# A change to a kernel

A Trainium2 kernel in raw Bass. Each change is traced through the code before it is run; then its result is given, and at the end why.

## The inputs

From the reference program:

~~~python
D_MODEL = 1024
BATCH = 1
SEQ = 512
DEPTH = 2
DEC_BATCH = 8
DEC_SEQ = 8
PAST_LEN = 2048
PAGE_SIZE = 128
N_EVEN = (DEPTH + 1) // 2
N_ODD = DEPTH // 2
ALPHA = (2 * DEPTH) ** 0.25
BETA = (8 * DEPTH) ** -0.25
LN_EPS = 1e-5
RMS_EPS = 1e-6
F32 = jnp.float32
A_WIDTH = D_MODEL // 2
POOL_WINDOWS = (2, 4, 8, 16)
A_GROUPS = len(POOL_WINDOWS)
A_GROUP_DIM = A_WIDTH // A_GROUPS
POOL_BUF = max(POOL_WINDOWS) - 1
B_WIDTH = D_MODEL // 2
B_HEADS = 4
B_HEAD_DIM = B_WIDTH // B_HEADS
CHUNK = 128
EVEN_IN = A_WIDTH + 2 * B_WIDTH
C_WIDTH = D_MODEL // 2
C_HEAD_DIM = 64
C_HEADS = C_WIDTH // C_HEAD_DIM
C_DECAY_LORA = 64
C_ICLR_LORA = 64
C_GATE_LORA = 128
C_COLS = 3 * C_WIDTH + C_DECAY_LORA + C_ICLR_LORA + C_GATE_LORA
RWKV_GN_EPS = 64e-5
D_HEADS = 8
D_NOPE = 64
D_ROPE = 32
D_VDIM = 64
Q_LORA = 256
KV_LORA = 128
D_WIDTH = D_HEADS * D_VDIM
D_COLS = Q_LORA + KV_LORA + D_ROPE
ODD_IN = C_COLS + D_COLS
MLA_SCALE = (D_NOPE + D_ROPE) ** -0.5
ROPE_BASE = 10000.0
~~~

The reference program's inputs, by name, type and shape:

~~~text
x_prompt: float32 [1, 512, 1024]
x_sample: float32 [8, 8, 1024]
state_pool_buf: float32 [1, 8, 15, 512]
state_rwkv: float32 [1, 8, 8, 64, 64]
state_shift: float32 [1, 8, 1, 1792]
cache_ckv: float32 [1, 160, 128, 128]
cache_kpe: float32 [1, 160, 128, 32]
page_table: int32 [8, 16]
ln_g: float32 [2, 2, 1024]
ln_b: float32 [2, 2, 1024]
w_in_even: float32 [1, 1024, 1536]
pool_w: float32 [1, 4, 128, 128]
pool_scale: float32 [1, 512]
sgu_ln_g: float32 [1, 512]
sgu_ln_b: float32 [1, 512]
sgu_w: float32 [1, 4, 128, 128]
sgu_b: float32 [1, 4, 128]
w_out_even: float32 [1, 1024, 1024]
w_in_odd: float32 [1, 1024, 2208]
rwkv_mu: float32 [1, 1792]
rwkv_w0: float32 [1, 512]
rwkv_w2: float32 [1, 64, 512]
rwkv_a0: float32 [1, 512]
rwkv_a2: float32 [1, 64, 512]
rwkv_g2: float32 [1, 128, 512]
rwkv_kk: float32 [1, 512]
rwkv_ka: float32 [1, 512]
rwkv_rk: float32 [1, 512]
rwkv_gn_g: float32 [1, 512]
rwkv_gn_b: float32 [1, 512]
mla_gq: float32 [1, 256]
mla_gkv: float32 [1, 128]
mla_wuq: float32 [1, 256, 768]
mla_wuk: float32 [1, 8, 128, 64]
mla_wuv: float32 [1, 8, 128, 64]
w_out_odd: float32 [1, 1024, 1024]
w_router: float32 [1024, 16]
router_bias: float32 [16]
w_gate: float32 [2, 16, 1024, 256]
w_up: float32 [2, 16, 1024, 256]
w_down: float32 [2, 16, 256, 1024]
~~~

## The kernel

This version passes the check below. Parts that the changes do not touch are left out, as marked.

~~~python
from contextlib import ExitStack
import numpy as np
import concourse.bass as bass
from concourse import mybir
ALU = mybir.AluOpType
ACT = mybir.ActivationFunctionType
AX = mybir.AxisListType
F32 = mybir.dt.float32
P = 128
D_MODEL = 1024
KC = D_MODEL // P
SEQ = 512
DEC_B, DEC_T = 8, 8
NS = DEC_B * DEC_T
T = SEQ + NS
ROWS = [P] * (SEQ // P) + [NS]
NT = len(ROWS)
# ... lines 18 to 33 left out
HD = 64
# ... lines 35 to 38 left out
N_EXP, EPG, NG = 16, 4, 4
# ... lines 40 to 44 left out
BIG = 1e30
SLOT = 2048
NSLOT = 5
def constant_table():
# ... lines 49 to 66 left out
    put("future", np.where(t <= i, 0.0, BIG))
# ... lines 68 to 92 left out
    put("unseen", np.where(seen, 0.0, BIG).reshape(P, -1))
# ... lines 94 to 97 left out
    put("iota", np.tile(np.arange(N_EXP) - float(N_EXP), (P, 1)))
# ... lines 99 to 127 left out
    before = lambda *names: [(name, t - 1, 0) for name in names] if t > 0 else []
    after = lambda *names: halves(t + 1, *names)
# ... lines 130 to 137 left out
    before = lambda *names: [(name, t - 1, 0) for name in names]
# ... lines 139 to 174 left out
FRONT = [("o", 0), ("p", 0), ("o", 1), ("mT", 0), ("p", 1), ("rt", 0), ("o", 2), ("mT", 1), ("p", 2), ("rt", 1),
         ("o", 3), ("mT", 2), ("p", 3), ("rt", 2), ("o", 4), ("p", 4), ("mT", 3), ("pos", 0), ("rt", 3),
         ("mT", 4), ("rt", 4), ("pos", 1)]
EARLY = [("o", 0), ("p", 0), ("o", 1), ("p", 1)]
FRONTS = [FRONT, [("mT", 0), ("o", 2), ("rt", 0)] + FRONT[FRONT.index(("mT", 1)):]]
assert sorted(EARLY + FRONTS[1]) == sorted(FRONT)
BATCHES = [(0, 3), (3, NT)]
C_ORDER = [12, 13, 4, 5, 6, 7, 0, 1, 2, 3, 8, 9, 10, 11]
PREPARE_JOBS = {"c": 2, "decay": 1, "iclr": 2, "norm": 2, "dT": 1, "bonus": 2, "cum": 1}
PREPARE = ([("c", 0), ("rms", 0), ("c", 1), ("ranks", 0), ("rope", 0), ("c", 2), ("iclr", 0), ("iclr", 1), ("decay", 0),
            ("latents", 0), ("c", 3), ("iclr", 2), ("iclr", 3), ("decay", 1), ("decay", 2), ("dT", 0), ("dT", 1), ("dT", 2),
            ("c", 4), ("dT", 3), ("dT", 4), ("decay", 3), ("decay", 4), ("key", 0), ("c", 5), ("key", 1), ("c", 6),
            ("norm", 0), ("key", 2), ("c", 7), ("norm", 1), ("key", 3), ("c", 8), ("norm", 2), ("bon", 0), ("bon", 1),
# ... lines 188 to 191 left out
for layer in range(LAYERS):
# ... lines 193 to 218 left out
def job(name, i=0):
    first, n = JOBS[name]
    assert 0 <= i < n, (name, i)
    return first + i
# ... lines 223 to 238 left out
BLOCKS = []
FIRST_EXPERT_BLOCK = []
BLOCK_AT = {}
def block(key, last_job):
    BLOCK_AT[key] = len(BLOCKS)
    BLOCKS.append((key, last_job))
# ... lines 245 to 248 left out
for layer in range(LAYERS):
    if layer == 1:
        for i, n in enumerate((7, 8, 6, 2, 3, 0, 1, 4, 5)):
            block(("oin", n), job(f"c{C_ORDER.index(2 * n + 1)}", 1) if n < 7 else job(f"dtok{NT - 1}"))
            if i % 3 == 2:
                for _ in range(2):
                    block(("scratch", f"{i}{_}"), None)
# ... lines 256 to 266 left out
LOADED = [n for n, (key, _) in enumerate(BLOCKS) if key[0] != "scratch"]
# ... lines 268 to 279 left out
def pack(spec, width, parts):
    out = np.zeros((P, width), np.float32)
# ... lines 282 to 285 left out
def lay_out(i):
    f = lambda name: np.asarray(i[name])
    rep = lambda a: np.broadcast_to(a.reshape(1, -1), (P, a.size))
# ... lines 289 to 368 left out
def program(nc, A, outs):
    ctx = ExitStack()
    with ctx:
# ... lines 372 to 386 left out
        work = sb("work", WORK)
# ... lines 388 to 436 left out
        logits_ready = sem("logits_ready")
        scores_ready = sem("scores_ready")
# ... lines 439 to 485 left out
        def bank(n, *shape):
            b = banks[n % NBANK]
            if not shape:
                return b[:, :]
            m = int(np.prod(shape))
            names = "abcd"[:len(shape)]
            v = b[:, 0:m]
            if len(shape) > 1:
                v = v.rearrange(f"p ({' '.join(names)}) -> p {' '.join(names)}", **dict(zip(names, shape)))
            return v
# ... lines 496 to 500 left out
        def take(eng, n):
            eng.wait_ge(filled[n % NBANK], n // NBANK + 1)
        def give(ins, n):
            ins.then_inc(emptied[n % NBANK], 1)
        def landed(eng, first, count):
            for n in range(max(first, first + count - NBANK), first + count):
                eng.wait_ge(emptied[n % NBANK], n // NBANK + 1)
# ... lines 508 to 526 left out
        def weights(pe, key):
            n = BLOCK_AT[key]
# ... lines 529 to 533 left out
            def step(ins):
                count[0] += 1
                ins.then_inc(s, 1)
                eng.wait_ge(s, count[0])
# ... lines 538 to 573 left out
        for _ in range(8):
# ... lines 575 to 578 left out
        score, biased, t0, t1, sel, gates, logit, both = g_
# ... lines 580 to 582 left out
        gs, gt, gm = (view(work, o + NT * NG * i, NT, NG) for i in range(3))
        o += 3 * NT * NG
        s1 = view(work, o, NT)
# ... lines 586 to 669 left out
        BG, KG = ([heads(2) for _ in range(2)] for _ in range(2))
        m_ = {k: heads() for k in ("M2", "N4", "M4", "XB", "W", "U", "V", "Q")}
        m_["A"], m_["GV"], m_["N2"], m_["XA"] = AG[:, 0], AG[:, 1], NX[:, 0], NX[:, 1]
        of_tile = [{k: heads() for k in ("Nd", "No", "Md", "G2")} for _ in range(2)]
# ... lines 674 to 679 left out
        E, FT, diag = (by_chunk(heads()) for _ in range(3))
# ... lines 681 to 743 left out
        def _(sp):
# ... lines 745 to 757 left out
            while n < len(BLOCKS):
                key = BLOCKS[n][0]
# ... lines 760 to 766 left out
                if key == ("scratch", 0):
# ... lines 768 to 779 left out
                if key[0] in ("w_gu", "w_down") and n - NSLOT >= FIRST_EXPERT_BLOCK[key[1]]:
                    layer = key[1]
# ... lines 782 to 808 left out
        def _(pool):
            def ln_params(k):
                pool.dma_start(lnp[:, :], A["ln"][k].partition_broadcast(P)).then_inc(ln_loaded, 16)
            def pool_mixture(layer):
                pool.wait_ge(rows_cleared, 16)
                pool.wait_ge(early_rows, layer + 1)
                for tile in range(NT):
                    if tile == BATCHES[1][0]:
# ... lines 817 to 835 left out
            def recurrence():
                pool.wait_ge(scaled_ready, 2 * NT)
                for tile in range(NT):
                    r = ROWS[tile]
                    d = of_tile[tile % 2]
                    for half in range(2):
                        one = c("ident64", r).unsqueeze(1).broadcast_to([r, 4, HD])
                        landed(pool, rec("bA", tile, half), 1)
                        pool.tensor_tensor(d["XA"][0:r, half], one, d["Nd"][0:r, half], ALU.subtract).then_inc(x0_ready, 1)
                    take(pool, rec("kA", tile, 1))
                    for a in (beta, kappa):
                        if tile < SAMPLE:
                            at = a[:, :, tok(tile)].rearrange("p j (c t) -> p j c t", c=2)
                            by = dec[:, :, 2 * tile:2 * tile + 2].unsqueeze(3).broadcast_to([P, 4, 2, CH])
                        else:
                            at = a[:, :, tok(tile)].rearrange("p j (b t) -> p j b t", b=DEC_B)
                            by = decS.unsqueeze(3).broadcast_to([P, 4, DEC_B, DEC_T])
                        pool.tensor_tensor(at, at, by, ALU.mult).then_inc(decayed, 1)
                    if tile < SAMPLE:
                        if tile > 0:
                            landed(pool, rec("EQ", tile - 1, 0), 2)
                        one = c("ident64").unsqueeze(1).unsqueeze(1).broadcast_to([P, 4, 2, HD])
                        by = dec[:, :, 2 * tile:2 * tile + 2].unsqueeze(3).broadcast_to([P, 4, 2, HD])
                        pool.tensor_tensor(diag, one, by, ALU.mult).then_inc(diag_ready, 1)
                    else:
# ... lines 861 to 867 left out
                        by = decS.unsqueeze(3).broadcast_to([P, 4, DEC_B, HD])
# ... lines 869 to 893 left out
            pool.dma_start(xrows[0:N_EXP * P].rearrange("(e p) d -> p e d", p=P), zero.unsqueeze(1).broadcast_to([P, N_EXP, D_MODEL]))\
# ... lines 895 to 918 left out
            kpe_of = kpeT[64:96, 0:SEQ].unsqueeze(1).broadcast_to([D_ROPE, 4, SEQ])
# ... lines 920 to 950 left out
        def _(pe):
# ... lines 952 to 969 left out
            def mixture(layer):
                L = f"{layer}."
                def router_logits(tile):
                    n = job(f"{L}rt{tile}")
# ... lines 974 to 981 left out
                def rows_before(batch):
                    n = job(f"{L}pos{batch}")
                    pos = bank(n, 3, N_EXP)
                    pe.wait_ge(counted, 2 * layer + batch + 1)
                    claim(pe, n)
                    at = work[:, both_at + N_EXP * 3 * batch:both_at + N_EXP * 3 * batch + 3 * N_EXP]
# ... lines 988 to 990 left out
                for kind, at in FRONTS[layer]:
# ... lines 992 to 999 left out
                    elif kind == "rt":
# ... lines 1001 to 1434 left out
            def attention(name, at):
# ... lines 1436 to 1513 left out
                    for b in range(DEC_B):
                        i = pe.matmul(bank(n, 4, NS)[rows[b % 2], b // 2, :], qlatS[:, b].rearrange("p h t -> p (h t)"),
                                      ckvT[:, SEQ:T], start=True, stop=True)
                    done(i, n)
                    claim(pe, n + 1)
                    for b in range(DEC_B):
                        i = pe.matmul(bank(n + 1, 4, NS)[rows[b % 2], b // 2, :], qpeS[0:32, b].rearrange("p h t -> p (h t)"),
                                      kpeT[0:32, SEQ:T], start=True, stop=True, tile_position=(0, HD * (b % 2)))
                    done(i, n + 1)
                elif name == "Sb":
                    for b in (2 * at, 2 * at + 1):
                        pe.wait_ge(keys_loaded[b % NPGB], 16 * (b // NPGB + 1))
                    for half in range(2):
                        for g in (2 * half, 2 * half + 1):
                            claim(pe, n + g)
                            for s, b in enumerate((2 * at, 2 * at + 1)):
                                pe.matmul(bank(n + g)[rows[s], :], qlatS[:, b].rearrange("p h t -> p (h t)"),
                                          kt[b % NPGB][:, 4 * g:4 * g + 4, :], start=True, stop=False)
                        for g in (2 * half, 2 * half + 1):
                            of = slice(32 * g, 32 * g + 32)
                            for s, b in enumerate((2 * at, 2 * at + 1)):
                                i = pe.matmul(bank(n + g)[rows[s], :], qpeS[of, b].rearrange("p h t -> p (h t)"),
                                              kr[b % NPGB][of, :], start=False, stop=True, tile_position=(32 * g, HD * s))
                            done(i, n + g)
                elif name == "Tb":
                    before = job(f"Sb{at}")
                    landed(pe, before, 4)
                    for g in range(5):
                        claim(pe, n + g)
                        for k in range(4 if g < 4 else 0):
                            i = pe.transpose(bank(n + g, 4, P)[:, k, :], sS[:, g, P * k:P * k + P], ident)
                        if g == 4:
                            i = pe.transpose(bank(n + g)[0:NS, 0:P], sOwn, ident)
                        done(i, n + g)
                elif name == "Ob":
                    landed(pe, job(f"Tb{at}"), 5)
                    for b in (2 * at, 2 * at + 1):
                        pe.wait_ge(values_loaded[b % NPGB], 16 * (b // NPGB + 1))
                    claim(pe, n)
                    for k in range(NPG):
                        for s, b in enumerate((2 * at, 2 * at + 1)):
                            pe.matmul(bank(n)[rows[s], 0:P], pTs[:, k, rows[s]], kv[b % NPGB][:, k, :],
                                      start=(k == 0), stop=False)
                    for s in range(2):
                        i = pe.matmul(bank(n)[rows[s], 0:P], pTo[0:NS, rows[s]], ckv[0:NS, NT - 1, :], start=False, stop=True)
                    done(i, n)
                elif name == "oT":
                    landed(pe, job(f"Ob{at}"), 1)
                    claim(pe, n)
                    done(pe.transpose(bank(n)[:, 0:P], oS, ident), n)
                elif name == "1.o":
                    for u in range(N_UNIT if at == 0 else 0):
                        landed(pe, job(f"O{u}"), 1)
                    half_output(1, 0, at)
                elif name == "1.p":
                    half_output(1, 1, at)
                elif name == "ydS":
                    for k in range(DEC_B // 2):
                        landed(pe, job(f"oT{k}"), 1)
                    claim(pe, n)
                    for h in range(NH):
                        i = pe.matmul(bank(n)[rows[h % 2], NS * (h // 2):NS * (h // 2) + NS], wuv[:, HD * h:HD * h + HD],
                                      oTs[:, h].rearrange("p b t -> p (b t)"), start=True, stop=True)
                    done(i, n)
                else:
                    assert False, name
            if LAYERS > 1:
                odd()
                mixture(1)
        @block.scalar
        def _(act):
            step = stepper(act, act_step)
            def copy_xT(name, tile):
                for g in range(2):
                    n = job(name, g)
                    take(act, n)
                    give(act.copy(xT[:, 4 * g:4 * g + 4, tok(tile)], bank(n, 4, P)[:, :, 0:ROWS[tile]]), n)
            def norm(k, tile):
                r = ROWS[tile]
                act.wait_ge(ln_var, NT * k + tile + 1)
# ... lines 1594 to 1601 stand in the diff
                    if (layer, tile) != (1, 0):
                        norm(2 * layer, tile)
                    if tile == 3:
                        router_scores(layer, 0)
                    copy_xT(f"{L}mT{tile}", tile)
                router_scores(layer, 1)
                act.wait_ge(ln_done, (2 * layer + 1) * NT)
                for tile in range(NT):
                    r = ROWS[tile]
                    act.activation(acc[0:r, tile, :], x[0:r, tile, :], ACT.Copy, scale=ALPHA).then_inc(acc_and_gates, 1)
                flag = is_crowded(act, layer)
                with act.If(flag > 0):
                    act.wait_ge(scattered[layer], 32 * NT)
                    for e in range(N_EXP):
                        for m in range(2):
                            for s, (a, nn) in enumerate(SPLITS):
                                n = job(f"{L}e{e}", 4 * m + 2 * s)
                                take(act, n)
                                give(act.activation(hg[:, e % 2, m, a:a + nn], bank(n)[:, 0:nn], ACT.Silu), n)
                    if layer == LAYERS - 1:
                        for tile in range(NT):
                            norm(2 * layer + 1, tile)
                with act.Else():
                    def load_rows(e):
                        act.dma_start(xg[:, e % NXG, :], xrows[P * e:P * e + P, :]).then_inc(xg_loaded[layer][e % NXG], 16)
                    def store_rows(e):
                        landed(act, ejob(layer, e, "D0"), 2)
                        act.dma_start(yrows[P * e:P * e + P, :], yS[:, e % NYS, :]).then_inc(y_stored[layer][e % NYS], 16)
                    act.wait_ge(scattered[layer], 32 * NT)
                    for e in range(NXG):
                        load_rows(e)
                    if layer == LAYERS - 1:
                        act.wait_ge(acc_and_gates, NT * LAYERS)
                        for tile in range(1, NT):
                            r = ROWS[tile]
                            for k in range(2):
                                act.activation(gate_matrix[0:r, tile - 1, k, 0:r], ident[0:r, 0:r], ACT.Copy,
                                               scale=gate2[0:r, tile, k:k + 1]).then_inc(acc_and_gates, 1)
                    for e in range(-1, N_EXP + 1):
                        if e + 1 < N_EXP:
                            n = ejob(layer, e + 1, "T0")
                            take(act, n)
                            give(act.copy(xgT[:, (e + 1) % 2, 0:4, :], bank(n, 4, P)), n)
                        if e > 0:
                            n = ejob(layer, e - 1, "HT")
                            take(act, n)
                            give(act.copy(hTS[:, (e - 1) % 2, :, :], bank(n, 2, P)), n)
                        if 0 <= e < N_EXP:
                            n = ejob(layer, e, "GU")
                            take(act, n)
                            if e > 0:
                                landed(act, ejob(layer, e - 1, "GU"), 1)
                            act.activation(hgS, bank(n)[:, 0:D_EXP], ACT.Silu).then_inc(silu_done[layer], 1)
                            if e + NXG < N_EXP:
                                take(act, ejob(layer, e, "T1"))
                                load_rows(e + NXG)
                            if e > 1:
                                store_rows(e - 2)
                        if e > 0:
                            n = ejob(layer, e - 1, "D0")
                            if e == N_EXP:
                                store_rows(N_EXP - 2)
                            if e - 1 >= NYS:
                                act.wait_ge(y_stored[layer][(e - 1) % NYS], 16 * ((e - 1) // NYS))
                            take(act, n)
                            give(act.copy(yS[:, (e - 1) % NYS, 0:512], bank(n)), n)
                    store_rows(N_EXP - 1)
                    if layer == LAYERS - 1:
                        for tile in range(NT):
                            norm(2 * layer + 1, tile)
            def gate(m):
                for s, (a, nn) in enumerate(HALVES):
                    n = au_job(m, s)
                    take(act, n)
                    give(act.activation(uT[:, m - 4, a:a + nn], bank(n)[:, 0:nn], ACT.Gelu), n)
            def pool_group(g):
                for s, (a, nn) in enumerate(SPLITS):
                    n = job(f"pool{g}", s)
                    take(act, n)
                    give(act.activation(cat[:, g, a:a + nn], bank(n)[:, 0:nn], ACT.Copy, scale=pscale[:, g:g + 1]), n)
# ... lines 1682 to 1714 left out
            def prepare(name, at):
# ... lines 1716 to 1729 left out
                elif name == "decay":
                    r = ROWS[at]
                    landed(act, n, 1)
                    act.activation(ld[at][0:r, :], ld[at][0:r, :], ACT.Sigmoid).then_inc(ld_ready, 1)
                elif name == "iclr":
                    for s, (a, nn) in enumerate(SPLITS):
                        take(act, n + s)
                        give(act.activation(beta[:, at, a:a + nn], bank(n + s)[:, 0:nn], ACT.Sigmoid, bias=a0[:, at:at + 1]),
# ... lines 1738 to 1748 left out
                elif name == "cum":
# ... lines 1750 to 1752 left out
                    if i == 0:
                        act.activation(xs[:, 13, :], xs[:, 13, :], ACT.Sigmoid).then_inc(act_step, 1)
# ... lines 1755 to 1853 left out
                    for g in range(4):
                        give(act.activation(sS[:, g, :], bank(n + g), ACT.Exp, scale=-1.0, bias=peakS,
                                            accum_out=sum5[:, g:g + 1]), n + g)
                elif name == "Tb":
                    if at > 0:
                        take(act, job(f"Ob{at - 1}"))
                    for g in (0, 2, 4):
                        take(act, n + g)
                        if g < 4:
                            give(act.copy(pTs[:, 4 * g:4 * g + 4, :], bank(n + g, 4, P)), n + g)
                        else:
                            give(act.copy(pTo[0:NS], bank(n + g)[0:NS, 0:P]), n + g)
                elif name == "scale":
                    norm(2, at)
                elif name == "oT":
                    take(act, n)
                    for s in range(2):
                        i = act.copy(oTs[:, :, 2 * at + s, :], ofpair(n)[:, s])
                    give(i, n)
            if LAYERS > 1:
                odd()
                mixture(1)
        @block.vector
        def _(dve):
            step = stepper(dve, dve_step)
            def row_stats(k, tile):
                r = ROWS[tile]
                for half in range(2):
                    i = dve.bn_stats(bn6[0:r, tile, half, :], acc[0:r, tile, 512 * half:512 * half + 512])
                step(i)
                step(dve.bn_aggr(mv[0:r, tile, :], bn6[0:r, tile, :, :]))
                dve.tensor_scalar(rstd[0:r, tile:tile + 1], mv[0:r, tile, 1:2], LN_EPS, None, ALU.add).then_inc(ln_var, 1)
            def sum_stats(tile):
                r = ROWS[tile]
                for half in range(2):
                    n = sum_job(tile, half)
                    take(dve, n)
                    i = dve.bn_stats(bn6[0:r, tile, half, :], bank(n)[0:r, :])
                step(i)
                step(dve.bn_aggr(mv[0:r, tile, :], bn6[0:r, tile, :, :]))
                dve.tensor_scalar(rstd[0:r, tile:tile + 1], mv[0:r, tile, 1:2], LN_EPS, None, ALU.add).then_inc(ln_var, 1)
            def center(k, tile):
                r = ROWS[tile]
                dve.wait_ge(ln_loaded, 16 * (k + 1))
                step(dve.scalar_tensor_tensor(x[0:r, tile, :], acc[0:r, tile, :], mv[0:r, tile, 0:1], lnp[0:r, 0:D_MODEL],
                                              ALU.subtract, ALU.mult))
            def center_sum(tile):
                r = ROWS[tile]
                dve.wait_ge(ln_loaded, 16 * 2 * LAYERS)
                for half in range(2):
                    cols = slice(512 * half, 512 * half + 512)
                    i = dve.scalar_tensor_tensor(x[0:r, tile, cols], bank(sum_job(tile, half))[0:r, :], mv[0:r, tile, 0:1],
                                                 lnp[0:r, cols], ALU.subtract, ALU.mult)
                step(i)
            def affine(k, tile):
                r = ROWS[tile]
                one = slice(tile, tile + 1)
                dve.wait_ge(ln_std, NT * k + tile + 1)
                step(dve.reciprocal(rstd[0:r, one], rstd[0:r, one]))
                for half, ready in enumerate((ln_left, ln_done)):
                    cols = slice(512 * half, 512 * half + 512)
                    dve.scalar_tensor_tensor(x[0:r, tile, cols], x[0:r, tile, cols], rstd[0:r, one],
                                             lnp[0:r, D_MODEL + 512 * half:D_MODEL + 512 * half + 512],
                                             ALU.mult, ALU.add).then_inc(ready, 1)
            def add_output(layer, half, tile):
                r = ROWS[tile]
                n = job(f"{layer}.{'op'[half]}{tile}")
                take(dve, n)
                cols = slice(512 * half, 512 * half + 512)
                give(dve.scalar_tensor_tensor(acc[0:r, tile, cols], x[0:r, tile, cols], ALPHA, bank(n)[0:r, :],
                                              ALU.mult, ALU.add), n)
            def norm_output(layer, tile):
                k = 2 * layer
                if (layer, tile) == (1, 0):
                    return
                for half in range(2):
                    if layer == 0 or ("op"[half], tile) not in EARLY:
                        add_output(layer, half, tile)
                for half in range(2):
                    landed(dve, job(f"{layer}.{'op'[half]}{tile}"), 1)
# ... lines 1934 to 1953 stand in the diff
            def route(layer, batch):
                a, b = BATCHES[batch]
                nt = b - a
# ... lines 1957 to 1965 stand in the diff
                both_of = of(t1)[:, :, 0:2 * NG]
                dve.tensor_tensor(hi, pair[:, :, :, 0], pair[:, :, :, 1], ALU.max)
                step(dve.tensor_tensor(both_of, pair[:, :, :, 0], pair[:, :, :, 1], ALU.add))
                hi2 = hi.rearrange("p t (g q) -> p t g q", q=2)
                sum2 = both_of.rearrange("p t (g q) -> p t g q", q=2)
# ... lines 1971 to 1979 stand in the diff
                dve.tensor_tensor(of(both), of(sel), of(t1), ALU.add).then_inc(sel_ready, 1)
                dve.wait_ge(sel_ready, 2 * layer + batch + 1)
                if batch == 0:
                    dve.tensor_copy(earlier[:, 1, :], both[:, 0, :])
                    dve.tensor_tensor(earlier[:, 2, :], both[:, 0, :], both[:, 1, :], ALU.add).then_inc(counted, 1)
                else:
                    dve.tensor_tensor(earlier[:, 1, :], earlier[:, 0, :], both[:, 3, :], ALU.add)
                    dve.tensor_tensor(earlier[NS:P, 2, :], earlier[NS:P, 0, :], both[NS:P, 3, :], ALU.add)
                    step(dve.tensor_tensor(earlier[0:NS, 2, :], earlier[0:NS, 0, :], both[0:NS, 3, :], ALU.add))
                    dve.tensor_tensor(earlier[0:NS, 2, :], earlier[0:NS, 2, :], both[0:NS, 4, :], ALU.add).then_inc(counted, 1)
                step(dve.tensor_tensor(of(gates), of(both), of(score), ALU.mult))
                step(dve.tensor_reduce(s2[:, a:b], of(gates), AX.X, ALU.add))
                step(dve.reciprocal(s2[:, a:b], s2[:, a:b]))
                step(dve.tensor_tensor(of(gates), of(gates), s2[:, a:b].unsqueeze(2).broadcast_to([P, nt, N_EXP]), ALU.mult))
            def assign(layer, batch):
                a, b = BATCHES[batch]
                nt = b - a
                of = lambda v: v[:, a:b]
                n = job(f"{layer}.pos{batch}")
                take(dve, n)
                pos = bank(n, 3, N_EXP)
                base = c("rowbase")
                if batch == 0:
                    give(dve.tensor_tensor(of(t0), pos, base.unsqueeze(1).broadcast_to([P, nt, N_EXP]), ALU.add), n)
                else:
                    dve.tensor_tensor(t0[:, 3], pos[:, 0], base, ALU.add)
                    dve.tensor_tensor(t0[0:NS, 4], pos[0:NS, 1], base[0:NS], ALU.add)
                    give(dve.tensor_reduce(s1[:, 0:1], pos[:, 2], AX.X, ALU.max), n)
                landed(dve, n, 1)
                for k, one in enumerate((sel, t1)):
                    dve.tensor_tensor(of(biased), of(one), of(t0), ALU.mult)
                    step(dve.tensor_tensor(of(one), of(one), of(gates), ALU.mult))
                    dve.tensor_reduce(row[:, a:b, k], of(biased), AX.X, ALU.add)
                    step(dve.tensor_reduce(gate2[:, a:b, k], of(one), AX.X, ALU.add))
                i = dve.tensor_copy(rowi[:, 2 * a:2 * b], row[:, a:b].rearrange("p t k -> p (t k)"))
                if batch == 0:
                    i.then_inc(early_rows, 1)
                    step(dve.tensor_tensor(earlier[:, 0, :], earlier[:, 2, :], both[:, 2, :], ALU.add))
                else:
                    step(dve.tensor_scalar(s1[:, 0:1], s1[:, 0:1], float(P), None, ALU.is_gt))
                    dve.tensor_copy(crowded[0:1, 0:1], s1[0:1, 0:1]).then_inc(rows_ready, 1)
            def mixture(layer):
# ... lines 2022 to 2028 stand in the diff
                norm_output(layer, 2)
                copy_logits(layer, 1)
                norm_output(layer, 3)
# ... lines 2032 to 2040 stand in the diff
                flag = is_crowded(dve, layer)
                steps_before = step.count[0]
                with dve.If(flag > 0):
                    for e in range(N_EXP):
                        for m in range(2):
                            for s, (a, nn) in enumerate(SPLITS):
                                n = job(f"{L}e{e}", 4 * m + 2 * s)
                                landed(dve, n, 1)
                                take(dve, n + 1)
                                give(dve.tensor_tensor(hT[:, e % 2, m, a:a + nn], hg[:, e % 2, m, a:a + nn],
                                                       bank(n + 1)[:, 0:nn], ALU.mult), n + 1)
                        for half in range(2):
                            for tile in range(NT):
                                r = ROWS[tile]
                                n = job(f"{L}e{e}", 8 + NT * half + tile)
                                take(dve, n)
                                cols = slice(512 * half, 512 * half + 512)
                                give(dve.scalar_tensor_tensor(acc[0:r, tile, cols], bank(n)[0:r, :], gates[0:r, tile, e:e + 1],
                                                              acc[0:r, tile, cols], ALU.mult, ALU.add), n)
                    landed_all(dve, f"{L}e{N_EXP - 1}")
                    dve.sem_inc(combined, 2 * NT)
                    for tile in range(NT):
                        row_stats(2 * layer + 1, tile)
                        center(2 * layer + 1, tile)
                        affine(2 * layer + 1, tile)
                steps_after = step.count[0]
                step.count[0] = steps_before
                with dve.Else():
                    for e in range(-1, N_EXP + 1):
                        if e + 1 < N_EXP:
                            n = ejob(layer, e + 1, "T1")
                            take(dve, n)
                            give(dve.tensor_copy(xgT[:, (e + 1) % 2, 4:8, :], bank(n, 4, P)), n)
                        if 0 <= e < N_EXP:
                            n = ejob(layer, e, "GU")
                            dve.wait_ge(silu_done[layer], e + 1)
                            give(dve.tensor_tensor(hS[:, e % 2, :], hgS, bank(n)[:, D_EXP:], ALU.mult), n)
                        if e > 0:
                            n = ejob(layer, e - 1, "D1")
                            if e - 1 >= NYS:
                                dve.wait_ge(y_stored[layer][(e - 1) % NYS], 16 * ((e - 1) // NYS))
                            take(dve, n)
                            give(dve.tensor_copy(yS[:, (e - 1) % NYS, 512:], bank(n)), n)
                    landed(dve, ejob(layer, N_EXP - 1, "D1") - NBANK + 1, NBANK)
                    if layer < LAYERS - 1:
                        skipped = (N_EXP * (8 + 2 * NT) - N_EXP * len(SPARSE)) // NBANK
                        for b in range(NBANK):
                            dve.sem_inc(filled[b], skipped)
                            dve.sem_inc(emptied[b], skipped)
                    for s in range(NSLOT):
                        first = FIRST_EXPERT_BLOCK[layer]
                        dve.sem_inc(slot_loaded[s], 16 * sum(1 for j in range(NSLOT, 3 * N_EXP) if (first + j) % NSLOT == s))
                    def add_row(tile, k):
                        r = ROWS[tile]
                        if k == 0:
                            dve.wait_ge(gathered[layer][tile], 32)
                        dve.scalar_tensor_tensor(acc[0:r, tile, :], yg[0:r, tile, k, :], gate2[0:r, tile, k:k + 1],
                                                 acc[0:r, tile, :], ALU.mult, ALU.add).then_inc(combined, 1)
                        dve.wait_ge(combined, 2 * NT * layer + 2 * tile + k + 1)
                    for tile in range(NT):
                        if layer < LAYERS - 1 or tile == 0:
                            add_row(tile, 0)
                            add_row(tile, 1)
                            row_stats(2 * layer + 1, tile)
                            center(2 * layer + 1, tile)
                        else:
                            sum_stats(tile)
                            center_sum(tile)
                        affine(2 * layer + 1, tile)
                assert step.count[0] == steps_after
            dve.memset(aP[:, :, 0:16], 0.0)
            dve.memset(stat[:, :], 0.0)
            dve.memset(vmv, 0.0)
            dve.memset(zero, 0.0)
            step(dve.memset(acc_t[:, :], 0.0))
            dve.memset(aS[:, :, :, 0:1], 0.0).then_inc(cleared, 1)
            dve.wait_ge(buf_loaded, 16)
            dve.wait_ge(cleared, 1)
            dve.tensor_copy(aS[:, :, :, 0:POOL_BUF], bufT).then_inc(buf_in_place, 1)
            dve.wait_ge(buf_in_place, 1)
# ... lines 2121 to 2130 left out
            def pool_windows(g):
                w = WINDOWS[g]
                landed(dve, au_job(g, 0), 2)
                for s, (src, tmp) in enumerate(((aP, sumP), (aS, sumS))):
                    cur = src[:, g]
                    own = cur
                    width = cur.shape[-1]
                    for lev in range(g + 1):
# ... lines 2139 to 2141 left out
                        if s == 0:
                            step(dve.tensor_tensor(new[:, lo:], cur[:, lo:], cur[:, lo - sh:width - sh], ALU.add))
                        else:
                            step(dve.tensor_tensor(new[:, :, lo:], cur[:, :, lo:], cur[:, :, lo - sh:width - sh], ALU.add))
# ... lines 2146 to 2183 left out
            step(dve.tensor_tensor(WT, WT, c("triu").unsqueeze(1).broadcast_to([P, HB, P]), ALU.mult))
            dve.tensor_tensor(WTs[0:NS], WTs[0:NS], c("triu", NS)[:, 0:NS].unsqueeze(1).broadcast_to([NS, HB, NS]),
# ... lines 2186 to 2223 left out
            def prepare(name, at, begin, tail):
# ... lines 2225 to 2284 left out
                elif name == "key":
# ... lines 2286 to 2326 left out
            def recurrence(name, tile, half):
                r, prompt = ROWS[tile], tile < SAMPLE
                d = of_tile[tile % 2]
                mask = lambda k: c(("m" if prompt else "s") + k, r).unsqueeze(1).broadcast_to([r, 4, HD])
# ... lines 2331 to 2412 left out
                elif name == "select":
                    landed(dve, rec("tokV", tile), 1)
                    landed(dve, rec("pt", tile), 1)
                    own = c("ofbatch").unsqueeze(2).broadcast_to([P, DEC_B, HD])
                    for h in range(NH):
                        dve.tensor_tensor(own_of[h], pv[:, h % 2, h // 2, :].unsqueeze(1).broadcast_to([P, DEC_B, HD]), own,
# ... lines 2419 to 2426 left out
            def attention(name, at):
# ... lines 2428 to 2451 left out
                elif name == "S":
                    for hh in range(2):
                        w = 2 * (at % 2) + hh
                        first = BIG
# ... lines 2456 to 2539 left out
~~~

## The check

Each version is built for the chip and then run in the instruction-level simulator with its race detector on. The run must end, and the outputs must be finite and agree with the reference within bounds. A version can fail by a data race, a semaphore race, a deadlock, NaN or inf, wrong values, a read of memory that it has not written, or a refusal by the build. The simulator fills memory that was never written with NaN and refuses most reads of bytes that still belong to an earlier tile.

## Change 1, to the kernel above

~~~diff
--- before.py
+++ after.py
@@ -1594,8 +1594,15 @@
                 act.activation(rstd[0:r, tile:tile + 1], rstd[0:r, tile:tile + 1], ACT.Sqrt).then_inc(ln_std, 1)
             def router_scores(layer, batch):
                 a, b = BATCHES[batch]
-                act.wait_ge(logits_ready, 2 * layer + batch + 1)
-                act.activation(score[:, a:b, :], logit[:, a:b, :], ACT.Sigmoid).then_inc(scores_ready, 1)
+                if batch == 0:
+                    act.wait_ge(logits_ready, layer + 1)
+                    act.activation(score[:, a:b, :], logit[:, a:b, :], ACT.Sigmoid).then_inc(scores_ready, 1)
+                else:
+                    for tile in range(a, b):
+                        r = ROWS[tile]
+                        n = job(f"{layer}.rt{tile}")
+                        take(act, n)
+                        give(act.activation(score[0:r, tile, :], bank(n)[0:r, 0:N_EXP], ACT.Sigmoid), n)
             def mixture(layer):
                 L = f"{layer}."
                 for tile in range(NT):
@@ -1934,20 +1941,20 @@
                 row_stats(k, tile)
                 center(k, tile)
                 affine(k, tile)
-            def first_of(out, key, top, a, b, width):
+            def first_of(out, key, top, a, b, width, op=ALU.is_equal):
                 nt = b - a
                 step(dve.tensor_reduce(top, key, AX.X, ALU.max))
                 step(dve.tensor_tensor(out, key, top.unsqueeze(2).broadcast_to([P, nt, width]), ALU.is_equal))
                 iota = c("iota")[:, 0:width].unsqueeze(1).broadcast_to([P, nt, width])
                 step(dve.tensor_tensor(out, out, iota, ALU.mult))
                 step(dve.tensor_reduce(top, out, AX.X, ALU.min))
-                step(dve.tensor_tensor(out, iota, top.unsqueeze(2).broadcast_to([P, nt, width]), ALU.is_equal))
+                step(dve.tensor_tensor(out, iota, top.unsqueeze(2).broadcast_to([P, nt, width]), op))
             def copy_logits(layer, tile):
                 r = ROWS[tile]
                 n = job(f"{layer}.rt{tile}")
                 take(dve, n)
                 give(dve.tensor_copy(logit[0:r, tile, :], bank(n)[0:r, 0:N_EXP]), n)
-                if tile + 1 in (b for _, b in BATCHES):
+                if tile + 1 == BATCHES[0][1]:
                     landed(dve, n, 1)
                     step(dve.memset(s2[:, 0:1], 0.0))
                     dve.memset(s2[:, 0:1], 0.0).then_inc(logits_ready, 1)
@@ -1957,9 +1964,12 @@
                 of = lambda v: v[:, a:b]
                 wide = lambda v: v.unsqueeze(3).broadcast_to([P, nt, NG, EPG])
                 v4 = lambda v: v[:, a:b].rearrange("p t (g e) -> p t g e", g=NG)
-                dve.wait_ge(scores_ready, 2 * layer + batch + 1)
                 if batch == 0:
+                    dve.wait_ge(scores_ready, layer + 1)
                     dve.wait_ge(router_loaded, 32)
+                else:
+                    for tile in range(a, b):
+                        landed(dve, job(f"{layer}.rt{tile}"), 1)
                 step(dve.tensor_tensor(of(biased), of(score), rbias.unsqueeze(1).broadcast_to([P, nt, N_EXP]), ALU.add))
                 pair = of(biased).rearrange("p t (q e) -> p t q e", e=2)
                 hi = of(t0)[:, :, 0:2 * NG]
@@ -1971,9 +1981,12 @@
                 dve.tensor_tensor(of(gs), hi2[:, :, :, 0], hi2[:, :, :, 1], ALU.add)
                 step(dve.tensor_tensor(of(gt), sum2[:, :, :, 0], sum2[:, :, :, 1], ALU.max))
                 step(dve.tensor_tensor(of(gs), of(gs), of(gt), ALU.max))
-                first_of(of(gm), of(gs), s1[:, a:b], a, b, NG)
-                step(dve.tensor_scalar(of(gt), of(gm), 2 * BIG, -BIG, ALU.mult, ALU.add))
-                step(dve.tensor_tensor(v4(t0), v4(biased), wide(of(gt)), ALU.min))
+                first_of(of(gm), of(gs), s1[:, a:b], a, b, NG, ALU.not_equal)
+                for t in range(a, b):
+                    one = lambda v: v[:, t].rearrange("p (g e) -> p g e", g=NG)
+                    i = dve.scalar_tensor_tensor(one(t0), gm[:, t].unsqueeze(2).broadcast_to([P, NG, EPG]), -BIG, one(biased),
+                                                 ALU.mult, ALU.add)
+                step(i)
                 first_of(of(sel), of(t0), s1[:, a:b], a, b, N_EXP)
                 step(dve.scalar_tensor_tensor(of(t0), of(sel), -2 * BIG, of(t0), ALU.mult, ALU.add))
                 first_of(of(t1), of(t0), s1[:, a:b], a, b, N_EXP)
@@ -2022,7 +2035,7 @@
                 L = f"{layer}."
                 dve.memset(nobody, 0.0)
                 dve.memset(earlier[:, 0, :], 0.0)
-                step(dve.memset(logit[:, NT - 1, :], 0.0))
+                step(dve.memset(score[:, NT - 1, :], 0.0))
                 norm_output(layer, 0)
                 norm_output(layer, 1)
                 copy_logits(layer, 0)
@@ -2032,9 +2045,7 @@
                 copy_logits(layer, 2)
                 route(layer, 0)
                 norm_output(layer, 4)
-                copy_logits(layer, 3)
                 assign(layer, 0)
-                copy_logits(layer, 4)
                 route(layer, 1)
                 assign(layer, 1)
                 dve.wait_ge(acc_and_gates, NT * (layer + 1))
~~~

### Trace

1. Hunks in order.
 - ACT `router_scores`: batch 0 waits `logits_ready >= layer + 1`; batch 1 takes the `rt3`/`rt4` banks and writes `score[0:r, tile]` straight from PSUM, with `give`.
 - DVE `first_of`: gains `op`, used by the last compare.
 - DVE `copy_logits`: raises `logits_ready` only for tile 2.
 - DVE `route`: batch 0 waits `scores_ready >= layer + 1`; batch 1 waits `landed` for `rt3`, `rt4`.
 - DVE `route` masking: `gm` is inverted by `not_equal`; per-tile `scalar_tensor_tensor` replaces scale plus `min`.
 - DVE `mixture`: the memset of `logit[:, 4]` becomes a memset of `score[:, 4]`; copies of logits 3 and 4 go.

2. Semaphore counts. `logits_ready` rises once per layer (tile 2, as `BATCHES[0][1]` is 3), to 1 and then 2; ACT waits 1, then 2. `scores_ready` rises once per layer; DVE waits 1, then 2. Neither threshold can be met by another increment.

3. Does any bank lose or gain an `emptied` increment? Previously DVE's `copy_logits(3)` and `(4)` emptied `rt3` and `rt4`; now ACT's `give` does so, once each. In `route`, `landed(dve, rt_n, 1)` waits `emptied[n % NBANK] >= n // NBANK + 1`, which only that `give` supplies for that use of the bank. The increment sits on the activation itself, so it marks completion and `score` is in place.

4. Can the later emptying deadlock? The tail of `FRONT` is `mT3, pos0, rt3, mT4, rt4, pos1`. ACT reaches `take` of `rt3` only after `copy_xT` of `mT4`. With `rt3` as job n, `mT4` is n+1 and n+2 (two jobs per `copy_xT`), `rt4` n+3, `pos1` n+4, if numbering follows the list. If NBANK is 8, the number of banks the chip has, the bank of `rt3` is next claimed at n+8, after `pos1`. `pos1` waits `counted`, which needs `route(1)`, which needs both ACT gives. ACT needs only `mT4` and `rt4`, and `mT4` needs `norm_output(4)`, which DVE issues before `assign(0)`. `assign(0)` needs `pos0`, ahead of `rt3` on PE. The order is acyclic.

5. Is the memset of `score` ordered with the ACT write of rows 0 to 63? The memset is inside `step`, so DVE waits for it before `norm_output(4)`, whose rows feed `mT4`, `rt4` and finally ACT's take. In layer 1 the memset follows layer 0's DVE reads of `score`, all inside steps, and layer 0's ACT writes, met by `landed`. The placement of `score` in `work` against attention buffers is in left-out lines; nothing printed shows a conflict.

6. Is the direct activation legal? ScalarE may read fp32 PSUM and writes SBUF here; shape is [128,16] for tile 3 and [64,16] for tile 4. `logit[:, 3:5]` is no longer read, so dropping its copies and memset leaves no unwritten read there.

7. The masking arithmetic. `first_of` ends with `iota != top`: 0 for the chosen group and 1 for the other three. Then `gm * -BIG + biased` gives `biased` exactly for the chosen group and about -1e30 elsewhere, as the old `min` did. The operands are [P,4,4] each and the lambda's `t` is used at once. `step(i)` follows the last of three (or two) instructions; VectorE is strict FIFO, as the PSUM page of the Trainium skill states, so the last one's completion covers the earlier ones of that queue. Finite and right for real rows.

8. Rows 64 to 127 of tile 4. The old memset made `logit` 0 there, and ACT applied Sigmoid over all 128 partitions of `score[:, a:b, :]`, giving 0.5. Now ACT writes only `score[0:64, 4, :]`, so the padded rows keep the memset's value of 0.0. Who reads them? `of(...)` is `v[:, a:b]`, with all partitions.
 - `biased = 0 + rbias`: finite. `sel` and `t1` become one-hot, and `both` has two ones.
 - `gates = both * score`: 0 in all 16 columns.
 - `tensor_reduce(s2[:, a:b], of(gates), AX.X, ALU.add)`: `s2[64:128, 4] = 0`.
 - `dve.reciprocal(s2[:, a:b], s2[:, a:b])`: 1/0, an inf. Before, the sum was 0.5 + 0.5 = 1 and the reciprocal 1.
 - `gates * s2`: 0 times inf, a NaN, in 64 rows of tile 4.

9. Does something close this? No epsilon or clamp stands between the reduce and the reciprocal, and nothing printed restricts it to `0:NS`. The NaN moves on in `assign`: `one * gates` over `of`, then `gate2[:, a:b, k]`, again NaN in padded rows.

10. Does it reach the output? Consumers read `gates[0:r, ...]` and `gate2[0:r, ...]`, with r = 64 for tile 4, and `gate_matrix` scales by `gate2[0:r]`. `row` is reduced from `biased = one * t0`, which is formed before `one` is multiplied by `gates`, so it stays finite. Printed lines therefore keep the NaN out of the outputs; the fault is inf and NaN on the way, in each layer's second batch, on every schedule.

11. Weighing. Semaphores, banks, masking and operand rules hold. The certain fault is the reciprocal of a zero sum in the padding rows, which the former value of 0.5 avoided. Whether it fails the check rests on the simulator refusing non-finite intermediates, since real rows are right. The forecast is that layer 0's `route(layer, 1)` produces inf at the reciprocal, followed by NaN in `gates`.

Verdict before the run: it produces NaN or inf (chance of passing: 24 in 100).

### Result

The version produced NaN or inf.

~~~text
NonfiniteError: work has 1024 nonfinite elements, 25%
~~~

## Trying a fix

Step 8 found this. The 64 padding rows times 16 experts give the 1024 nonfinite elements, a quarter of the 128 × 2 × 16 operand in `work`, at the multiply by broadcast `s2`. The repair must seed those rows of `score` with a positive finite value.

~~~diff
--- before.py
+++ after.py
@@ -2036,5 +2036,5 @@
                 dve.memset(nobody, 0.0)
                 dve.memset(earlier[:, 0, :], 0.0)
-                step(dve.memset(score[:, NT - 1, :], 0.0))
+                step(dve.memset(score[:, NT - 1, :], 0.5))
                 norm_output(layer, 0)
                 norm_output(layer, 1)
~~~

With 0.5 in the padding rows of `score`, two chosen experts sum to 1 in `s2`, the reciprocal is 1 and `gates` stays finite, as before the change. ACT still overwrites rows 0 to 63 with real scores. No count, wait or allocation changes. The remaining risk is a fault hidden so far: `score` is now cleared early in layer 1, and its overlap with attention buffers in `work` rests on left-out lines. That risk looks small. Chance of passing: 88 in 100.

The patched version passed the check.

The run confirms that nonzero padding rows in `score` cure the fault; the patched version was not run on a chip. It adds no wait and gives up no part of the change. "The repair must seed those rows of `score` with a positive finite value" is too strong: limiting tile 4's sum, its reciprocal and the multiply of `gates` by `s2` to `0:NS` could also keep the zero sum away, untried. "at the multiply" is a likely reading; the message names no instruction.

## Why change 1 failed

A reciprocal over all partitions whose result a later full-partition instruction reads, as the multiply of `gates` by `s2` does here, needs a nonzero sum in the padding rows too. Before the change, `logit` was zeroed there and Sigmoid ran over all 128 partitions, so each chosen expert gave 0.5 and the two summed to 1. Past `gate2`, the printed consumers slice `0:r` and `row` is formed without `gates`, so probably only the checker objects (on a chip, not run).

The trace in hindsight. The forecast was right, by the right cause, and step 8 decided it. The result settles step 11's doubt whether the check refuses nonfinite values in padding that the outputs do not use: it does where a full-partition instruction reads them, as the multiply of `gates` by `s2` does here. Step 4 assumed that NBANK is 8 and that jobs are numbered in list order; step 5 left the placement of `score` in `work` to left-out lines. The patched version keeps the same ACT reads of the `rt3` and `rt4` banks and the memset of `score` in its early place, and passed, so neither doubt produced a fault there.

To carry over. When a full-partition activation is narrowed to the valid rows, recompute what the padding rows now hold and follow that value through every full-partition reduce and reciprocal: Sigmoid of 0 is 0.5, and a memset of 0.0 does not replace it.
